# A change to a kernel

A Trainium2 kernel in raw Bass. Each change is traced through the code before it is run; then its result is given, and at the end why.

## The inputs

From the reference program:

~~~python
D_MODEL = 1024
BATCH = 1
SEQ = 512
DEPTH = 2
DEC_BATCH = 8
DEC_SEQ = 4
PAST_LEN = 512
PAGE_SIZE = 128
MIX_WIDTH = D_MODEL
W_A = MIX_WIDTH // 4
W_B = MIX_WIDTH // 4
W_C = MIX_WIDTH // 4
W_D = MIX_WIDTH - W_A - W_B - W_C
A_HEADS = 4
A_HEAD_DIM = W_A // A_HEADS
ROT_DIM = A_HEAD_DIM // 4
ROPE_THETA = 500000.0
IDX_HEADS = 4
IDX_DIM = 32
IDX_ROT_DIM = IDX_DIM // 4
TOPK_MAX = 256
Q_BLOCK = 128
B_HEAD = 64
B_HEADS = W_B // B_HEAD
DECAY_LORA = 32
AAA_LORA = 32
GATE_LORA = 64
B_PROJ = 3 * W_B + DECAY_LORA + AAA_LORA + GATE_LORA
LNX_EPS = 64e-5
C_CONV = 3
D_HEADS = 4
D_BLOCK = W_D // D_HEADS
D_CONV = 4
LRU_C = 8.0
N_EXPERTS = 16
N_GROUPS = 4
EXPERTS_PER_GROUP = N_EXPERTS // N_GROUPS
TOP_K_EXPERTS = 2
D_EXPERT = 256
LN_EPS = 1e-5
DEEPNORM_ALPHA = (2 * DEPTH) ** 0.25
DEEPNORM_BETA = (8 * DEPTH) ** -0.25
A_Q = 0
A_K = A_Q + W_A
A_V = A_K + W_A
A_QI = A_V + W_A
A_KI = A_QI + IDX_HEADS * IDX_DIM
A_WI = A_KI + IDX_DIM
A_END = A_WI + IDX_HEADS
~~~

The reference program's inputs, by name, type and shape:

~~~text
x_prompt: float32 [1, 512, 1024]
x_sample: float32 [8, 4, 1024]
cache_k: float32 [2, 40, 128, 4, 64]
cache_v: float32 [2, 40, 128, 4, 64]
cache_ik: float32 [2, 40, 128, 32]
page_table: int32 [8, 4]
state_rwkv: float32 [2, 8, 4, 64, 64]
state_rwkv_shift: float32 [2, 8, 1, 896]
state_conv_c: float32 [2, 8, 2, 256]
state_conv_d: float32 [2, 8, 3, 256]
state_lru: float32 [2, 8, 256]
w_in: float32 [2, 1024, 3108]
w_out: float32 [2, 1024, 1024]
idx_ln_g: float32 [2, 32]
idx_ln_b: float32 [2, 32]
rwkv_mu: float32 [2, 896]
rwkv_w0: float32 [2, 256]
rwkv_w2: float32 [2, 32, 256]
rwkv_a0: float32 [2, 256]
rwkv_a2: float32 [2, 32, 256]
rwkv_g2: float32 [2, 64, 256]
rwkv_kk: float32 [2, 256]
rwkv_ka: float32 [2, 256]
rwkv_rk: float32 [2, 4, 64]
rwkv_lnx_g: float32 [2, 256]
rwkv_lnx_b: float32 [2, 256]
convc_w: float32 [2, 3, 256]
convd_w: float32 [2, 4, 256]
convd_b: float32 [2, 256]
lru_gx_w: float32 [2, 4, 64, 64]
lru_gx_b: float32 [2, 256]
lru_ga_w: float32 [2, 4, 64, 64]
lru_ga_b: float32 [2, 256]
lru_lam: float32 [2, 256]
ln1_g: float32 [2, 1024]
ln1_b: float32 [2, 1024]
ln2_g: float32 [2, 1024]
ln2_b: float32 [2, 1024]
w_router: float32 [1024, 16]
router_bias: float32 [16]
moe_w_gate: float32 [2, 16, 1024, 256]
moe_w_up: float32 [2, 16, 1024, 256]
moe_w_down: float32 [2, 16, 256, 1024]
~~~

## The kernel

This version passes the check below. Parts that the changes do not touch are left out, as marked.

~~~python
from contextlib import ExitStack
import numpy as np
import concourse.bass as bass
from concourse import mybir
F32 = mybir.dt.float32
I32 = mybir.dt.int32
ALU = mybir.AluOpType
ACT = mybir.ActivationFunctionType
AX = mybir.AxisListType
DM = 1024
SEQ = 512
DEPTH = 2
# ... lines 13 to 17 left out
T = SEQ + NS
TP = SEQ + 64
P = 128
# ... lines 21 to 28 left out
NEXP, DEXP = 16, 256
BLOCKS = NEXP + 2 * T // P
# ... lines 31 to 54 left out
def constants():
# ... lines 56 to 99 left out
    put("reset", np.broadcast_to(reset, (P, TP)))
    put("ones", np.ones((P, 1)))
    put("group_order", np.broadcast_to(4.0 - np.arange(4), (P, 4)))
# ... lines 103 to 109 stand in the diff
    rows_mm=10, rows_copied=10, fm_mm=NCH, fm_copied=NCH, fm_used=NCH, rows_ready=1, rows_stored=96, lora_act=1, ki_var=1, ki_std=1,
    lam_abs=1, lam_exp=1, lam_sum=1, lam_log=1, job_mm=14, job_out=14, conv_done=2, kk_in=1, cum_ready=1, bonus_in=1,
    dz_ready=1, d_tanh=1, gelu_in=1, gelu_tanh=1, om_ready=1, om_sqrt=1, exps_ready=1, cols_ready=1, states_zeroed=1,
    rwc_v=24, rw_in=4, rw_mm=4 * RW_PE, rw_v=4 * RW_DVE, rw_a=4 * RW_ACT,
# ... lines 114 to 120 left out
    xg0_in=8 * BLOCKS, xg1_in=8 * BLOCKS, xgt_mm=BLOCKS, xgt_copied=BLOCKS, gu_mm=BLOCKS, silu_done=BLOCKS, h_ready=BLOCKS,
    ht_mm=BLOCKS, ht_copied=BLOCKS, down_mm=BLOCKS, y_copied_a=BLOCKS, y_copied_v=BLOCKS,
    y0_stored=8 * BLOCKS, y1_stored=8 * BLOCKS, yg0_in=32, yg1_in=32, yg2_in=32, yg3_in=32, yg4_in=32,
)
ONCE = ("const_in", "x_in", "zeroed", "zeros_out")
START = dict(mix_mm=1, rw_mm=1, xt_copied=1, h_ready=1, ln_done=5, xgt_copied=1, ht_copied=1,
             y_copied_a=1, y_copied_v=1, y0_stored=1, y1_stored=1, x_kept=1)
def nth(l, name, n):
    return l * PER_LAYER[name] + (n + START.get(name, 0))
ARENA = 52100
class Map:
    pass
def memory(arena):
    m = Map()
    end = 0
# ... lines 136 to 147 left out
    C0, WR0, X0, A0 = region(CONST_W), region(KC * NEXP + NEXP), region(5 * DM), region(5 * ACOLS)
# ... lines 149 to 156 left out
    m.w_router, m.router_bias = view(WR0, KC, NEXP), view(WR0 + KC * NEXP, NEXP)
# ... lines 158 to 161 left out
    m.ln = view(LN0, 2, DM)
# ... lines 163 to 168 left out
    m.gsig, m.gsel, m.gates = (view(SM0 + 84 + 80 * k, 5, NEXP) for k in range(3))
    m.g16 = [view(SM0 + 324 + 80 * k, 5, NEXP) for k in range(3)]
# ... lines 171 to 196 left out
    m.D, m.DT, m.E, m.D2, m.D2T, m.D4, m.D4T, m.X, m.XT_, m.FT, m.Zs = r[:11]
# ... lines 198 to 225 left out
    m.xgT, m.silu, m.h, m.hT = view(R4 + 2048, KC, P), view(R4 + 3072, DEXP), view(R4 + 3328, DEXP), view(R4 + 3584, 2, P)
    m.yg = view(R2, 5, 2, DM)
    m.before, m.all1 = view(YT0, P), view(YT0 + P, P)
    m.chosen, m.slot, m.hot_hi, m.hot_lo = (view(YT0 + 256 + 80 * k, 5, NEXP) for k in range(4))
    m.extra, m.extra_sum, m.shift_to, m.own = (view(YT0 + 576 + NEXP * k, NEXP) for k in range(4))
    m.beyond, m.count = view(YT0 + 640, 8, NEXP), view(YT0 + 768, 8)
    m.hi, m.lo, m.gate_hi, m.gate_lo = (view(YT0 + 776 + 5 * k, 5) for k in range(4))
    return m
def program(nc, din, dout):
# ... lines 235 to 245 stand in the diff
        @block.sync
        def _(sp):
            sync_program(sp, s, m, din, dout)
# ... lines 249 to 260 left out
def layer_of(ap, l):
    names = "abcdef"[:len(ap.shape) - 1]
    return ap[bass.ds(l, 1)].rearrange(f"z {' '.join(names)} -> (z {names[0]}) {' '.join(names[1:])}")
def sync_program(sp, s, m, din, dout):
# ... lines 265 to 272 left out
    with sp.Fori(0, DEPTH) as l:
# ... lines 274 to 277 left out
        for n in range(NCH):
# ... lines 279 to 281 left out
            if n == 2:
                for g in range(2):
                    for j in range(4):
                        for c in range(NPAGE):
                            b = (4 * g + j) * NPAGE + c
                            page = sp.value_load(pages[0:1, b:b + 1], min_val=0, max_val=NPHYS - 1)
                            sp.dma_start(m.ik[32 * j:32 * j + 32, g, PAGE * c:PAGE * c + PAGE],
                                         din["cache_ik"][bass.ds(l * NPHYS + page, 1)].rearrange("z d k -> d (z k)"))\
                                .then_inc(s["ik_in"], 16)
        sp.wait_ge(s["states_zeroed"], nth(l, "states_zeroed", 1))
        for q in range(2):
            for h in range(2):
                rows = slice(64 * h, 64 * h + 64)
                sp.dma_start(m.TB[rows, q, :, rows], layer_of(din["state_rwkv"], l)[64 * (2 * q + h):64 * (2 * q + h) + 64])\
                    .then_inc(s["state_in"], 16)
        sp.wait_ge(s["zeros_out"], 16 * BLOCKS // 2)
        sp.wait_ge(s["ln_done"], nth(l, "ln_done", 0))
        sp.dma_start(m.ln, layer_of(din["ln"], l * 2).partition_broadcast(P)).then_inc(s["ln_in"], 16)
        sp.wait_ge(s["rw_done"], nth(l, "rw_done", 1))
        for q in range(2):
            for h in range(2):
                rows = slice(64 * h, 64 * h + 64)
# ... lines 304 to 306 left out
        for g in range(2):
            with sp.Fori(0, 4) as j:
                for c in range(NPAGE):
                    page = sp.value_load(pages[0:1, bass.ds(j * NPAGE + (16 * g + c), 1)], min_val=0, max_val=NPHYS - 1)
                    if g and c == 0:
                        sp.wait_ge(s["state_out"], nth(l, "state_out", 128))
                    sp.dma_start(m.K[g][:, :, bass.ds(j, 1), PAGE * c:PAGE * c + PAGE],
                                 din["cache_k"][bass.ds(l * NPHYS + page, 1)].rearrange("z p q k -> p q z k"))\
# ... lines 315 to 317 left out
        def block_weights(k, expert, moe_in):
            sp.dma_start(m.w_gu[k], layer_of(din["w_gu"], l * NEXP + expert)).then_inc(moe_in, 16)
            sp.dma_start(m.w_dn[k], layer_of(din["w_dn"], l * NEXP + expert)).then_inc(moe_in, 16)
        def block_rows(k, block, xg_in):
            sp.dma_start(m.xg[k], m.rows_in.rearrange("(n p) d -> p n d", p=P)[:, bass.ds(block, 1), :]
                         .rearrange("p n d -> p (n d)")).then_inc(xg_in, 16)
# ... lines 324 to 326 left out
        for k, moe_in in enumerate((s["moe0_in"], s["moe1_in"])):
            block_weights(k, k, moe_in)
        sp.wait_ge(s["x_scattered"], nth(l, "x_scattered", 160))
        for k, xg_in in enumerate((s["xg0_in"], s["xg1_in"])):
            block_rows(k, k, xg_in)
        with sp.Fori(1, NEXP // 2) as e:
            for k, (moe_in, xg_in) in enumerate(((s["moe0_in"], s["xg0_in"]), (s["moe1_in"], s["xg1_in"]))):
# ... lines 334 to 345 stand in the diff
    def gain_and_bias(l, first):
        pool.wait_ge(s["ln_in"], nth(l, "ln_in", 16 + 16 * (first > 0)))
        for i in range(5):
            n = P if i < NT else NS
            pool.wait_ge(s["ln_mid"], nth(l, "ln_mid", first + i + 1))
            pool.tensor_tensor(m.x[0:n, i, :], m.x[0:n, i, :], m.ln[0:n, 0, :], ALU.mult)
            pool.drain()
            pool.tensor_tensor(m.x[0:n, i, :], m.x[0:n, i, :], m.ln[0:n, 1, :], ALU.add).then_inc(s["ln_done"], 1)
    for _ in range(5):
        pool.drain().then_inc(s["ln_done"], 1)
    pool.memset(m.ln, 0.0)
    pool.drain()
    pool.wait_ge(s["rows_mm"], 10)
    for n in range(BLOCKS // 2):
        pool.dma_start(m.rows_in.rearrange("(n p) d -> p n d", p=P)[:, 2 * n:2 * n + 2, :], m.ln).then_inc(s["zeros_out"], 16)
    with pool.Fori(0, DEPTH) as l:
        pool.wait_ge(s["rows_ready"], nth(l, "rows_ready", 1))
        for name, a, w in (("k", WA, WA), ("v", 2 * WA, WA), ("ik", C_KI, 32)):
            pool.dma_start(layer_of(dout[name + "_p"], l).rearrange("(i p) f -> p i f", p=P), m.A[:, 0:NT, a:a + w])\
                .then_inc(s["rows_stored"], 16)
# ... lines 366 to 371 left out
        for g in range(2):
            with pool.Fori(0, 4) as j:
                for c in range(NPAGE):
                    page = pool.value_load(m.pages[0:1, bass.ds(j * NPAGE + (16 * g + c), 1)], min_val=0, max_val=NPHYS - 1)
                    pool.dma_start(m.V[g][:, bass.ds(j, 1), c, :],
                                   din["cache_v"][bass.ds(l * NPHYS + page, 1)].rearrange("z k f -> k z f"))\
                        .then_inc((s["v0_in"], s["v1_in"])[g], 16)
        gain_and_bias(l, 0)
        pool.wait_ge(s["zeros_out"], 16 * BLOCKS // 2)
        pool.wait_ge(s["idx_ready"], nth(l, "idx_ready", 1))
        pool.tensor_tensor(m.turn, m.const("ones"), m.const("ones"), ALU.add)
        pool.drain()
        for i in range(5):
            n = P if i < NT else NS
            for k in range(2):
                pool.indirect_dma_start(m.rows_in, bass.IndirectOffsetOnAxis(ap=m.slots[0:n, k, i:i + 1], axis=0),
                                        m.x[0:n, i, :], None).then_inc(s["x_scattered"], 16)
        pool.wait_ge(s["y0_stored"], nth(l, "y0_stored", 8 * BLOCKS))
        pool.wait_ge(s["y1_stored"], nth(l, "y1_stored", 8 * BLOCKS))
        pool.tensor_tensor(m.turn, m.const("ones"), m.const("ones"), ALU.add)
        pool.drain()
        for i, yg_in in enumerate((s["yg0_in"], s["yg1_in"], s["yg2_in"], s["yg3_in"], s["yg4_in"])):
            n = P if i < NT else NS
            for k in range(2):
                pool.indirect_dma_start(m.yg[0:n, i, k, :], None, m.rows_out,
                                        bass.IndirectOffsetOnAxis(ap=m.slots[0:n, k, i:i + 1], axis=0)).then_inc(yg_in, 16)
# ... lines 398 to 402 left out
def tensor_program(pe, s, m, ps):
    ident = m.const("ident")
    chunks = [(0, SEQ), (SEQ, TP - SEQ)]
    def row_tile(i):
        return slice(i * P, i * P + (P if i < NT else NS))
    def row_projection(l):
        pe.wait_ge(s["wa_in"], nth(l, "wa_in", 16))
        for i in range(5):
            n = P if i < NT else NS
            for h, (a, w) in enumerate(((0, 512), (512, ACOLS - 512))):
# ... lines 413 to 475 left out
    def column_jobs(l):
# ... lines 477 to 495 left out
        for rows in (slice(0, 32), slice(32, 64)):
# ... lines 497 to 504 left out
    def rwkv_loop(l):
        with pe.Fori(0, 4) as g:
# ... lines 507 to 512 left out
                mm = pe.matmul(ps[:, 1, 128 * k:128 * k + 128], m.AE[:, k, :], m.BE[:, k, :], start=True, stop=True)
            mm.then_inc(s["rw_mm"], 1)
            for b, tile in ((4, m.BE), (5, m.KE), (6, m.VE)):
# ... lines 516 to 552 stand in the diff
                    o = ps[:, 4, 128 * p:128 * p + 128]
                    pe.matmul(o, m.Mak[:, k, :], m.VEt[:, k, :], start=True, stop=False)
                    mm = pe.matmul(o, m.AE[:, k, :], m.Tst[:, p, :], start=False, stop=True)
                mm.then_inc(s["rw_mm"], 1)
                pe.wait_ge(s["rwc_v"], nth(l, "rwc_v", g * 6 + 3 * c + 1))
                for p in range(2):
                    mm = pe.matmul(ps[:, 5, 128 * p:128 * p + 128], m.Zs[:, 2 * c + p, :], m.W[:, p, :], start=True, stop=True)
                mm.then_inc(s["rw_mm"], 1)
                pe.wait_ge(s["rwc_v"], nth(l, "rwc_v", g * 6 + 3 * c + 2))
                for p in range(2):
                    k = 2 * c + p
                    o = ps[:, 6, 128 * p:128 * p + 128]
                    pe.matmul(o, m.BEt[:, k, :], m.U[:, p, :], start=True, stop=False)
# ... lines 566 to 572 stand in the diff
                    pe.matmul(o, m.VEt[:, k, :], m.attn[:, 1, k, :], start=True, stop=False)
                    pe.matmul(o, m.U[:, p, :], m.attn[:, 0, k, :], start=False, stop=False)
                    mm = pe.matmul(o, m.Tst[:, p, :], m.RC[:, k, :], start=False, stop=True)
                mm.then_inc(s["rw_mm"], 1)
                pe.wait_ge(s["rwc_v"], nth(l, "rwc_v", g * 6 + 3 * c + 3))
    def rwkv_sample(l):
# ... lines 579 to 587 left out
        for b, tile in ((4, m.BE), (5, m.KE), (6, m.VE)):
            for k in range(2):
                mm = pe.transpose(ps[:, b, 128 * k:128 * k + 128], tile[:, k, :], ident)
        mm.then_inc(s["rws_mm"], 1)
        pe.wait_ge(s["rws_v"], nth(l, "rws_v", 1))
        for k in range(2):
            mm = pe.matmul(ps[:, 0, 128 * k:128 * k + 128], m.DT[:, k, :], m.D[:, k, :], start=True, stop=True)
        mm.then_inc(s["rws_mm"], 1)
        pe.wait_ge(s["rws_v"], nth(l, "rws_v", 2))
        for k in range(2):
            mm = pe.matmul(ps[:, 1, 128 * k:128 * k + 128], m.DT[:, k, :], m.X[:, k, :], start=True, stop=True)
# ... lines 599 to 608 left out
        for p in range(2):
            mm = pe.matmul(ps[:, 5, 128 * p:128 * p + 128], m.X[:, p, :], m.W[:, p, :], start=True, stop=True)
# ... lines 611 to 630 left out
        for step, src in enumerate((m.yb, m.y2)):
# ... lines 632 to 676 left out
    def sample_attention(l):
# ... lines 678 to 694 left out
        for g in range(2):
# ... lines 696 to 701 left out
            pe.transpose(ps[0:NS, 5, 0:P], m.s_lg[g][:, PAST:T], ident).then_inc(s["s_pt_mm"], 1)
# ... lines 703 to 740 left out
    def experts(l):
        pe.wait_ge(s["xt_copied"], nth(l, "xt_copied", 5))
        for i in range(5):
            n = P if i < NT else NS
            for c in range(KC):
                mm = pe.matmul(ps[0:n, 7, NEXP * i:NEXP * i + NEXP], m.xT[:, c, row_tile(i)], m.w_router[:, c, :],
# ... lines 747 to 749 left out
        for i in range(6):
            o = ps[:, 6, NEXP * i:NEXP * i + NEXP]
# ... lines 752 to 758 left out
        def rows_to_columns(e, k):
            pe.wait_ge((s["xg0_in"], s["xg1_in"])[k], nth(l, f"xg{k}_in", e * 16 + 16))
            pe.wait_ge(s["xgt_copied"], nth(l, "xgt_copied", e * 2 + k))
            for c in range(KC):
                mm = pe.transpose(ps[:, c // 4, P * (c % 4):P * (c % 4) + P], m.xg[k][:, P * c:P * c + P], ident)
            mm.then_inc(s["xgt_mm"], 1)
        def gate_and_up(e, k):
            pe.wait_ge((s["moe0_in"], s["moe1_in"])[k], nth(l, f"moe{k}_in", e * 32 + 32))
            pe.wait_ge(s["h_ready"], nth(l, "h_ready", e * 2 + k))
            pe.wait_ge(s["xgt_copied"], nth(l, "xgt_copied", e * 2 + (k + 1)))
            for c in range(KC):
                mm = pe.matmul(ps[:, 3, :], m.xgT[:, c, :], m.w_gu[k][:, c, :], start=c == 0, stop=c == KC - 1)
            mm.then_inc(s["gu_mm"], 1)
        def hidden_to_columns(e, k):
            pe.wait_ge(s["ht_copied"], nth(l, "ht_copied", e * 2 + k))
            pe.wait_ge(s["h_ready"], nth(l, "h_ready", e * 2 + (k + 1)))
            for f in range(2):
                mm = pe.transpose(ps[:, 2, P * f:P * f + P], m.h[:, P * f:P * f + P], ident)
            mm.then_inc(s["ht_mm"], 1)
        def down(e, k):
            pe.wait_ge(s["y_copied_a"], nth(l, "y_copied_a", e * 2 + k))
            pe.wait_ge(s["y_copied_v"], nth(l, "y_copied_v", e * 2 + k))
            pe.wait_ge(s["ht_copied"], nth(l, "ht_copied", e * 2 + (k + 1)))
            for h in range(2):
                for f in range(2):
                    mm = pe.matmul(ps[:, 5 + h, :], m.hT[:, f, :], m.w_dn[k][:, f, 512 * h:512 * h + 512],
                                   start=f == 0, stop=f == 1)
# ... lines 786 to 804 stand in the diff
    pe.wait_ge(s["const_in"], 64)
    pe.wait_ge(s["x_in"], 32)
    with pe.Fori(0, DEPTH) as l:
# ... lines 808 to 819 left out
def scalar_program(act, s, m, ps, dout):
    def copy(out, in_):
        return act.activation(out, in_, ACT.Copy)
    def seqs(ap):
        return ap.rearrange("p (b t) -> p b t", t=DS)
    def projections(l):
        for k in range(10):
# ... lines 827 to 830 left out
            copy(m.A[0:n, i, a:a + w], ps[0:n, k % 2, 0:w]).then_inc(s["rows_copied"], 1)
# ... lines 832 to 836 left out
        for n in range(NCH):
# ... lines 838 to 841 left out
            if n < 7:
                copy(shift[:, n, 0:1], ps[:, 2 + n % 2, SEQ - 1:SEQ])
                copy(shift[:, n, 1:9], sample[:, :, DS - 1])
            copy(m.fm_p[n % 4][:, 3:3 + SEQ], ps[:, 2 + n % 2, :])
            copy(m.fm_s[n % 4][:, :, 3:7], sample).then_inc(s["fm_copied"], 1)
# ... lines 847 to 892 left out
    def rwkv(l):
        with act.Fori(0, 4) as g:
            def mm(n):
                act.wait_ge(s["rw_mm"], nth(l, "rw_mm", g * RW_PE + n))
            mm(2)
# ... lines 898 to 909 stand in the diff
        for b, t in ((4, m.BEt), (5, m.KEt), (6, m.VEt)):
            ins = copy(t[:, 0:2, :].rearrange("p k n -> p (k n)"), ps[:, b, 0:256])
        ins.then_inc(s["rws_a"], 1)
        act.wait_ge(s["rws_mm"], nth(l, "rws_mm", 7))
        copy(m.yb[:, :, SEQ:TP], ps[:, 7, 0:128].rearrange("p (q t) -> p q t", q=2)).then_inc(s["rws_a"], 1)
# ... lines 915 to 941 left out
    def sample_indexer(l):
        act.wait_ge(s["s_idx_mm"], nth(l, "s_idx_mm", 1))
        copy(m.WB, ps[:, 7, 256:256 + 4 * NS].rearrange("p (h b t) -> p b h t", h=4, t=DS))
        dots = m.relu[0].rearrange("p (c j n) -> p c j n", j=4, n=16)
        for j, bank in enumerate((7, 0, 1, 6)):
            act.activation(dots[:, :, j, :], ps[:, bank, 0:P].rearrange("p (c n) -> p c n", n=16), ACT.Relu, scale=32 ** -0.5)
            ins = act.activation(m.relu_n[0:NS, j, :], ps[0:NS, bank, P:P + NS], ACT.Relu, scale=32 ** -0.5)
        ins.then_inc(s["s_relu"], 1)
    def sample_scores(l):
        act.wait_ge(s["s_tr_mm"], nth(l, "s_tr_mm", 1))
        copy(m.score[3][0:NS, 0:PAST], ps[0:NS, 0, :]).then_inc(s["s_score"], 1)
    def attention(l):
# ... lines 954 to 959 left out
        def turned(i):
            for h in range(4):
                act.wait_ge(s["pt_mm"], nth(l, "pt_mm", 4 * i + h + 1))
                copy(m.pT[i % 2][:, h, 0:P * (i + 1)], ps[:, 4 + h % 2, 0:P * (i + 1)]).then_inc(s["pt_copied"], 1)
# ... lines 964 to 973 left out
        for g in range(2):
            act.wait_ge(s["s_lg_mm"], nth(l, "s_lg_mm", g + 1))
            copy(m.s_lg[g][:, 0:PAST], ps[:, 2 - 2 * g, :])
            copy(m.s_lg[g][:, PAST:T], ps[:, 3 - 2 * g, 0:NS]).then_inc(s["s_lg"], 1)
# ... lines 978 to 981 left out
        for g in range(2):
            act.wait_ge(s["s_pt_mm"], nth(l, "s_pt_mm", g + 1))
            copy(m.s_pT[g], ps[:, 4, :])
            copy(m.s_pTn[g][0:NS, :], ps[0:NS, 5, 0:P]).then_inc(s["s_pt"], 1)
# ... lines 986 to 991 left out
    def norm(l, first):
# ... lines 993 to 1000 left out
        for i in range(5):
            n = P if i < NT else NS
            act.wait_ge(s["xt_mm"], nth(l, "xt_mm", first + i + 1))
            for h in range(2):
                ins = copy(m.xT[:, 4 * h:4 * h + 4, P * i:P * i + n], ps[:, 4 + h, 0:4 * n].rearrange("p (c t) -> p c t", c=4))
# ... lines 1006 to 1011 left out
    def experts(l):
        act.wait_ge(s["router_mm"], nth(l, "router_mm", 1))
        act.activation(m.gsig[:, 0:NT, :], ps[:, 7, 0:NT * NEXP].rearrange("p (i e) -> p i e", e=NEXP), ACT.Sigmoid)
        act.activation(m.gsig[0:NS, NT, :], ps[0:NS, 7, NT * NEXP:5 * NEXP], ACT.Sigmoid).then_inc(s["router_sig"], 1)
        def columns_of_rows(e, k):
            act.wait_ge(s["xgt_mm"], nth(l, "xgt_mm", e * 2 + (k + 1)))
            copy(m.xgT.rearrange("p (h c) n -> p h (c n)", h=2), ps[:, 0:2, :]).then_inc(s["xgt_copied"], 1)
        def silu(e, k):
            act.wait_ge(s["h_ready"], nth(l, "h_ready", e * 2 + k))
            act.wait_ge(s["gu_mm"], nth(l, "gu_mm", e * 2 + (k + 1)))
            act.activation(m.silu, ps[:, 3, 0:DEXP], ACT.Silu).then_inc(s["silu_done"], 1)
        def rows_back(e, k):
            act.wait_ge((s["y0_stored"], s["y1_stored"])[k], nth(l, f"y{k}_stored", e * 16))
            act.wait_ge(s["down_mm"], nth(l, "down_mm", e * 2 + (k + 1)))
            copy(m.y[k][:, 0:512], ps[:, 5, :]).then_inc(s["y_copied_a"], 1)
        def store(e, k):
            act.wait_ge(s["y_copied_a"], nth(l, "y_copied_a", e * 2 + (k + 1)))
            act.wait_ge(s["y_copied_v"], nth(l, "y_copied_v", e * 2 + (k + 1)))
            act.dma_start(m.rows_out.rearrange("(n p) d -> p n d", p=P)[:, bass.ds(e * 2 + k, 1), :]
# ... lines 1031 to 1049 stand in the diff
    act.wait_ge(s["zeroed"], 1)
    with act.Fori(0, DEPTH) as l:
        softplus_steps(l)
# ... lines 1053 to 1059 left out
def vector_program(dve, s, m, ps):
    tt, ts, stt = dve.tensor_tensor, dve.tensor_scalar, dve.scalar_tensor_tensor
    mul, add, sub = ALU.mult, ALU.add, ALU.subtract
    ident = m.const("ident")
# ... lines 1064 to 1067 left out
    def softplus(l):
        L = m.lam
        stt(L[0], m.param("lam"), -1.0, m.param("lam"), mul, ALU.max).then_inc(s["lam_abs"], 1)
        ts(L[7], m.param("lam"), -1.0, 0.0, mul, ALU.max)
        ts(m.omka, m.param("ka"), -1.0, 1.0, mul, add)
        dve.wait_ge(s["lam_exp"], nth(l, "lam_exp", 1))
        ts(L[2], L[1], 1.0, None, add).then_inc(s["lam_sum"], 1)
        dve.wait_ge(s["lam_log"], nth(l, "lam_log", 1))
        ts(L[4], L[2], 1.0, None, ALU.is_equal)
# ... lines 1077 to 1087 left out
        ts(L[6], L[6], 8.0, None, mul)
# ... lines 1089 to 1096 left out
    def row_stage(l):
# ... lines 1098 to 1107 left out
        dve.tensor_reduce(m.kist[1], m.ki_2, AX.X, add).then_inc(s["ki_var"], 1)
# ... lines 1109 to 1215 left out
    def column_math(l):
# ... lines 1217 to 1281 left out
        ts(m.bv, m.bv, 1e-12, None, ALU.max)
# ... lines 1283 to 1291 left out
    def chunk_inputs(at, n):
        def chunks(t, rows):
            return t[rows, :, at].rearrange("p q (c t) -> p c q t", t=CH)
        def four(t):
            return t.rearrange("p (c q) n -> p c q n", q=2)[:, 0:n]
        r, v = m.Z[:, 0:2, :], m.Z[:, 4:6, :]
        for h in range(2):
            rows = slice(64 * h, 64 * h + 64)
            for c in range(n):
                def cut(t):
                    return chunks(t, rows)[:, c]
                def put(t):
                    return four(t)[rows, c, :, rows]
# ... lines 1305 to 1308 left out
        everyone = slice(0, P)
        for c in range(n):
            tt(four(m.RC)[:, c], chunks(r, everyone)[:, c], chunks(m.ec, everyone)[:, c], mul)
    def flat(t, n=4):
        return t[:, 0:n, :].rearrange("p k n -> p (k n)")
    def mask(out, bank, name, n, sem=None):
        w = CONST[name][1]
        k = 8 if w == CH else n
        ins = tt(out, ps[:, bank, 0:k * w].rearrange("p (k n) -> p k n", n=w),
# ... lines 1318 to 1324 stand in the diff
            dve.drain()
            mm(0)
            chunk_inputs(bass.ds(g * (2 * CH), 2 * CH), 2)
            for c in range(2):
                dve.tensor_copy(m.pc[:, c, :], m.ec[:, :, bass.ds(g * (2 * CH) + (c * CH + CH - 1), 1)]
# ... lines 1330 to 1332 left out
            mask(m.D, 0, "strict_near", 4).then_inc(s["rw_v"], 1)
            mask(m.DT, 1, "strict_near_t", 4).then_inc(s["rw_v"], 1)
# ... lines 1335 to 1365 stand in the diff
        chunk_inputs(slice(SEQ, TP), 1)
        dve.drain()
# ... lines 1368 to 1377 left out
        mask(m.D[:, 0:2], 0, "s_strict", 2)
        mask(m.DT[:, 0:2], 1, "s_strict_t", 2)
        mask(m.Mak[:, 0:2], 2, "s_strict", 2)
        for a in range(2):
            tt(m.attn[:, a, 0:2, :], ps[:, 3, 256 * a:256 * a + 128].rearrange("p (k n) -> p k n", n=CH),
               m.const("s_incl").unsqueeze(1).broadcast_to([P, 2, CH]), mul)
        dve.drain().then_inc(s["rws_v"], 1)
        dve.wait_ge(s["rws_mm"], nth(l, "rws_mm", 3))
        tt(m.X[:, 0:2], ps[:, 0, 0:256].rearrange("p (k n) -> p k n", n=P), ident.unsqueeze(1).broadcast_to([P, 2, P]), add)\
# ... lines 1387 to 1389 left out
        tt(m.X[:, 0:2], ps[:, 1, 0:256].rearrange("p (k n) -> p k n", n=P), m.X[:, 0:2], add).then_inc(s["rws_v"], 1)
        dve.wait_ge(s["rws_mm"], nth(l, "rws_mm", 5))
        dve.tensor_copy(flat(m.W, 2), ps[:, 4, 0:256]).then_inc(s["rws_v"], 1)
        dve.wait_ge(s["rws_mm"], nth(l, "rws_mm", 6))
        dve.tensor_copy(flat(m.U, 2), ps[:, 5, 0:256]).then_inc(s["rws_v"], 1)
        ec = m.ec[:, :, SEQ:T].rearrange("p q (b t) -> p q b t", t=DS)
        own = m.const("s_rows").unsqueeze(2).broadcast_to([P, DB, P])
        for p in range(2):
# ... lines 1398 to 1401 left out
            tt(m.UEb, m.U[:, p, :].unsqueeze(1).broadcast_to([P, DB, P]), own, mul)
            tt(m.VEb, m.VEt[:, p, :].unsqueeze(1).broadcast_to([P, DB, P]), own, mul)
# ... lines 1404 to 1515 left out
    def attention(l):
# ... lines 1517 to 1523 left out
        def masked(i):
# ... lines 1525 to 1530 left out
            tt(x, ps[:, 0:4, 0:w], bias.unsqueeze(1).broadcast_to([P, 4, w]), add).then_inc(s["lg_taken"], 1)
            dve.drain()
            dve.tensor_reduce(m.nmax[i % 2], x, AX.X, ALU.max, negate=True).then_inc(s["lg_ready"], 1)
        def normed(i):
# ... lines 1535 to 1539 left out
            tt(x, x, m.rsum[i % 2].unsqueeze(2).broadcast_to([P, 4, w]), mul).then_inc(s["p_ready"], 1)
# ... lines 1541 to 1547 left out
        for g in range(2):
            dve.wait_ge(s["s_lg"], nth(l, "s_lg", g + 1))
            dve.tensor_reduce(m.nmax[g][:, 0:1], m.s_lg[g], AX.X, ALU.max, negate=True).then_inc(s["s_max"], 1)
        for g in range(2):
# ... lines 1552 to 1554 left out
            ts(m.s_lg[g], m.s_lg[g], m.rsum[g][:, 0:1], None, mul).then_inc(s["s_p"], 1)
    def norm(l, first, residual):
# ... lines 1557 to 1573 left out
        def scale(i):
# ... lines 1575 to 1578 left out
            ts(m.x[0:n, i, :], m.x[0:n, i, :], m.mv[i % 2][0:n, 0:1], m.std[i % 2][0:n], sub, mul).then_inc(s["ln_mid"], 1)
# ... lines 1580 to 1585 left out
    def router(l):
# ... lines 1587 to 1641 left out
        tt(m.gates, a, m.g1[2].unsqueeze(2).broadcast_to([P, 5, NEXP]), mul)
    def dispatch(l):
        order = m.const("expert_order")
        dve.wait_ge(s["slots_mm"], nth(l, "slots_mm", 1))
        pos = ps[:, 6, 0:5 * NEXP].rearrange("p (i e) -> p i e", e=NEXP)
        total = ps[:, 6, 5 * NEXP:6 * NEXP]
        ts(m.extra, total, float(P), None, ALU.is_gt)
        for k in range(2, -(-T // P)):
            dve.drain()
            stt(m.extra, total, float(P * k), m.extra, ALU.is_gt, add)
        dve.drain()
        dve.tensor_tensor_scan(m.extra_sum, m.const("ones").broadcast_to([P, NEXP]), m.extra, 0.0, mul, add)
        ts(m.own, order, -float(P), float(P * NEXP), mul, add)
        dve.drain()
        tt(m.shift_to, m.extra_sum, m.extra, sub)
        dve.drain()
        ts(m.shift_to, m.shift_to, float(NEXP - 1), float(P), add, mul)
        dve.drain()
        tt(m.shift_to, m.shift_to, m.own, sub)
        ts(m.slot, pos, float(P), None, ALU.is_ge)
        dve.drain()
        tt(m.slot, m.slot, m.shift_to.unsqueeze(1).broadcast_to([P, 5, NEXP]), mul)
# ... lines 1664 to 1666 left out
        tt(m.slot, m.slot, m.own.unsqueeze(1).broadcast_to([P, 5, NEXP]), add)
# ... lines 1668 to 1670 left out
        dve.tensor_reduce(m.hi, m.slot, AX.X, ALU.max)
        dve.tensor_reduce(m.lo, m.slot, AX.X, add)
        dve.drain()
        tt(m.lo, m.lo, m.hi, sub)
        tt(m.hot_hi, m.slot, m.hi.unsqueeze(2).broadcast_to([P, 5, NEXP]), ALU.is_equal)
        dve.drain()
        tt(m.hot_lo, m.slot, m.lo.unsqueeze(2).broadcast_to([P, 5, NEXP]), ALU.is_equal)
        tt(m.hot_hi, m.hot_hi, m.gates, mul)
        ts(m.slots[:, 0, :], m.hi, -1.0, None, add)
# ... lines 1680 to 1685 stand in the diff
        dve.drain()
        dve.tensor_reduce(m.gate_lo, m.hot_lo, AX.X, add)
        ts(m.beyond[0:1], m.beyond[0:1], float(NEXP), None, ALU.is_le)
        dve.drain()
        dve.tensor_reduce(m.count[0:1], m.beyond[0:1], AX.X, add)
        dve.drain()
        ts(m.extra_expert, m.count[0:1], float(NEXP - 1), None, ALU.min)
        dve.drain().then_inc(s["idx_ready"], 1)
    def experts(l):
# ... lines 1695 to 1699 left out
        for i in range(5):
            n = P if i < NT else NS
            ts(m.x[0:n, i, :], m.x[0:n, i, :], ALPHA, None, mul)
        def hidden(e, k):
            dve.wait_ge(s["silu_done"], nth(l, "silu_done", e * 2 + (k + 1)))
            tt(m.h, m.silu, ps[:, 3, DEXP:2 * DEXP], mul).then_inc(s["h_ready"], 1)
        def hidden_columns(e, k):
            dve.wait_ge(s["ht_mm"], nth(l, "ht_mm", e * 2 + (k + 1)))
            dve.tensor_copy(m.hT.rearrange("p f n -> p (f n)"), ps[:, 2, 0:DEXP]).then_inc(s["ht_copied"], 1)
        def rows_back(e, k):
            dve.wait_ge((s["y0_stored"], s["y1_stored"])[k], nth(l, f"y{k}_stored", e * 16))
# ... lines 1711 to 1727 stand in the diff
    for name in ("h_ready", "ht_copied", "y_copied_v"):
        dve.drain().then_inc(s[name], 1)
    dve.wait_ge(s["const_in"], 64)
    with dve.Fori(0, DEPTH) as l:
# ... lines 1732 to 1833 left out
    sp = o["state_p"].reshape(L, 1, 4, 64, 64).transpose(0, 1, 2, 4, 3)
# ... lines 1835 to 1842 left out
~~~

## The check

Each version is built for the chip and then run in the instruction-level simulator with its race detector on. The run must end, and the outputs must be finite and agree with the reference within bounds. A version can fail by a data race, a semaphore race, a deadlock, NaN or inf, wrong values, a read of memory that it has not written, or a refusal by the build. The simulator fills memory that was never written with NaN and refuses most reads of bytes that still belong to an earlier tile.

## Change 1, to the kernel above

~~~diff
--- before.py
+++ after.py
@@ -103,7 +103,7 @@
     put("expert_order", np.broadcast_to(16.0 - np.arange(16), (P, 16)))
     put("eps", np.broadcast_to(np.array([1e-5, 64e-5], np.float32), (P, 2)))
     return c
-RW_PE, RW_DVE, RW_ACT = 21, 16, 5
+RW_PE, RW_DVE, RW_ACT = 34, 23, 11
 PER_LAYER = dict(
     params_in=16, wa_in=16, wf0_in=96, wf1_in=96, wf2_in=80, ln_in=32, ik_in=16 * DB * NPAGE, k0_in=8 * DB * NPAGE, k1_in=8 * DB * NPAGE, v0_in=8 * DB * NPAGE, v1_in=8 * DB * NPAGE,
     state_in=64, wout_in=16, moe0_in=16 * BLOCKS, moe1_in=16 * BLOCKS,
@@ -235,11 +235,12 @@
     with ExitStack() as ctx:
         arena = ctx.enter_context(nc.sbuf_tensor("arena", [P, ARENA], F32))
         pages = ctx.enter_context(nc.sbuf_tensor("pages", [1, DB * NPAGE], I32))
-        ints = ctx.enter_context(nc.sbuf_tensor("ints", [P, 18], I32))
+        ints = ctx.enter_context(nc.sbuf_tensor("ints", [P, 19], I32))
         ps = ctx.enter_context(nc.psum_tensor("ps", [P, 8, 512], F32))
         s = {name: ctx.enter_context(nc.semaphore(name)) for name in (*PER_LAYER, *ONCE)}
         m = memory(arena)
         m.pages, m.slots, m.extra_expert = pages, ints[:, 0:10].rearrange("p (k i) -> p k i", k=2), ints[0:1, 10:18]
+        m.extra_blocks = ints[0:1, 18:19]
         m.rows_in = nc.dram_tensor("rows_in", (BLOCKS * P, DM), F32, kind="Internal").ap()
         m.rows_out = nc.dram_tensor("rows_out", (BLOCKS * P, DM), F32, kind="Internal").ap()
         block = ctx.enter_context(nc.Block())
@@ -334,12 +335,19 @@
                 sp.wait_ge(s["down_mm"], nth(l, "down_mm", e * 2 + (k - 1)))
                 block_rows(k, e * 2 + k, xg_in)
                 block_weights(k, e * 2 + k, moe_in)
+        extra = sp.value_load(m.extra_blocks, min_val=0, max_val=BLOCKS - NEXP)
         with sp.Fori(0, (BLOCKS - NEXP) // 2) as e:
-            for k, (moe_in, xg_in) in enumerate(((s["moe0_in"], s["xg0_in"]), (s["moe1_in"], s["xg1_in"]))):
-                expert = sp.value_load(m.extra_expert[0:1, bass.ds(e * 2 + k, 1)], min_val=0, max_val=NEXP - 1)
-                sp.wait_ge(s["down_mm"], nth(l, "down_mm", e * 2 + (NEXP + k - 1)))
-                block_rows(k, e * 2 + (NEXP + k), xg_in)
-                block_weights(k, expert, moe_in)
+            with sp.If(extra > e * 2):
+                for k, (moe_in, xg_in) in enumerate(((s["moe0_in"], s["xg0_in"]), (s["moe1_in"], s["xg1_in"]))):
+                    expert = sp.value_load(m.extra_expert[0:1, bass.ds(e * 2 + k, 1)], min_val=0, max_val=NEXP - 1)
+                    sp.wait_ge(s["down_mm"], nth(l, "down_mm", e * 2 + (NEXP + k - 1)))
+                    block_rows(k, e * 2 + (NEXP + k), xg_in)
+                    block_weights(k, expert, moe_in)
+            with sp.If(extra <= e * 2):
+                sp.drain().then_inc(s["xg0_in"], 16)
+                sp.drain().then_inc(s["xg1_in"], 16)
+                sp.drain().then_inc(s["moe0_in"], 32)
+                sp.drain().then_inc(s["moe1_in"], 32)
         sp.wait_ge(s["ln_done"], nth(l, "ln_done", 5))
         sp.dma_start(m.ln, layer_of(din["ln"], l * 2 + 1).partition_broadcast(P)).then_inc(s["ln_in"], 16)
 def pool_program(pool, s, m, din, dout):
@@ -516,37 +524,46 @@
                 for k in range(4):
                     mm = pe.transpose(ps[:, b, 128 * k:128 * k + 128], tile[:, k, :], ident)
             mm.then_inc(s["rw_mm"], 1)
-            def four(bank, lhsT, rhs):
-                for k in range(4):
-                    mm = pe.matmul(ps[:, bank, 128 * k:128 * k + 128], lhsT[:, k, :], rhs[:, k, :], start=True, stop=True)
+            def two(c, bank, lhsT, rhs):
+                for p in range(2):
+                    k = 2 * c + p
+                    mm = pe.matmul(ps[:, 4 * c + bank, 128 * p:128 * p + 128], lhsT[:, k, :], rhs[:, k, :], start=True, stop=True)
                 mm.then_inc(s["rw_mm"], 1)
             pe.wait_ge(s["rw_v"], nth(l, "rw_v", g * RW_DVE + 5))
-            for bank, lhsT, rhs in ((0, m.DT, m.D), (1, m.D, m.DT)):
-                four(bank, lhsT, rhs)
-            pe.wait_ge(s["rw_v"], nth(l, "rw_v", g * RW_DVE + 7))
-            for bank, lhsT, rhs in ((2, m.D2T, m.D2), (3, m.D2, m.D2T)):
-                four(bank, lhsT, rhs)
-            pe.wait_ge(s["rw_v"], nth(l, "rw_v", g * RW_DVE + 9))
-            four(0, m.D4T, m.D4)
-            pe.wait_ge(s["rw_v"], nth(l, "rw_v", g * RW_DVE + 10))
-            four(1, m.D4T, m.X)
-            pe.wait_ge(s["rw_v"], nth(l, "rw_v", g * RW_DVE + 11))
-            four(2, m.D2T, m.X)
-            pe.wait_ge(s["rw_v"], nth(l, "rw_v", g * RW_DVE + 12))
-            four(3, m.DT, m.X)
-            pe.wait_ge(s["rw_v"], nth(l, "rw_v", g * RW_DVE + 13))
-            for k in range(4):
-                mm = pe.transpose(ps[:, 0, 128 * k:128 * k + 128], m.X[:, k, :], ident)
-            mm.then_inc(s["rw_mm"], 1)
-            pe.wait_ge(s["rw_a"], nth(l, "rw_a", g * RW_ACT + 2))
-            four(1, m.E, m.XT_)
-            pe.wait_ge(s["rw_a"], nth(l, "rw_a", g * RW_ACT + 3))
-            four(2, m.FT, m.X)
-            pe.wait_ge(s["rw_v"], nth(l, "rw_v", g * RW_DVE + 14))
-            four(3, m.FT, m.Zs)
-            pe.wait_ge(s["rw_v"], nth(l, "rw_v", g * RW_DVE + 15))
-            four(0, m.FT, m.Zs)
-            pe.wait_ge(s["rw_v"], nth(l, "rw_v", g * RW_DVE + 16))
+            for c in range(2):
+                if c:
+                    pe.wait_ge(s["rw_a"], nth(l, "rw_a", g * RW_ACT + 1))
+                two(c, 0, m.DT, m.D)
+                two(c, 1, m.D, m.DT)
+            for c in range(2):
+                pe.wait_ge(s["rw_v"], nth(l, "rw_v", g * RW_DVE + 6 + c))
+                pe.wait_ge(s["rw_a"], nth(l, "rw_a", g * RW_ACT + 2 + c))
+                two(c, 2, m.D2T, m.D2)
+                two(c, 3, m.D2, m.D2T)
+            for c in range(2):
+                pe.wait_ge(s["rw_v"], nth(l, "rw_v", g * RW_DVE + 8 + c))
+                pe.wait_ge(s["rw_a"], nth(l, "rw_a", g * RW_ACT + 4 + c))
+                two(c, 0, m.D4T, m.D4)
+            for step, lhsT in enumerate((m.D4T, m.D2T, m.DT)):
+                for c in range(2):
+                    pe.wait_ge(s["rw_v"], nth(l, "rw_v", g * RW_DVE + 10 + 2 * step + c))
+                    two(c, 1 + step, lhsT, m.X)
+            for c in range(2):
+                pe.wait_ge(s["rw_v"], nth(l, "rw_v", g * RW_DVE + 16 + c))
+                for p in range(2):
+                    mm = pe.transpose(ps[:, 4 * c, 128 * p:128 * p + 128], m.X[:, 2 * c + p, :], ident)
+                mm.then_inc(s["rw_mm"], 1)
+            for c in range(2):
+                pe.wait_ge(s["rw_a"], nth(l, "rw_a", g * RW_ACT + 6 + c))
+                two(c, 1, m.E, m.XT_)
+            for c in range(2):
+                pe.wait_ge(s["rw_a"], nth(l, "rw_a", g * RW_ACT + 8 + c))
+                two(c, 2, m.FT, m.X)
+            for step in range(2):
+                for c in range(2):
+                    pe.wait_ge(s["rw_v"], nth(l, "rw_v", g * RW_DVE + 18 + 2 * step + c))
+                    two(c, (3, 0)[step], m.FT, m.Zs)
+            pe.wait_ge(s["rw_v"], nth(l, "rw_v", g * RW_DVE + 23))
             for c in range(2):
                 for p in range(2):
                     k = 2 * c + p
@@ -566,7 +583,7 @@
                     pe.matmul(o, m.KEt[:, k, :], m.VEt[:, k, :], start=False, stop=False)
                     pe.matmul(o, ident, m.Tst[:, p, :], start=False, stop=True)
                 if c:
-                    pe.wait_ge(s["rw_a"], nth(l, "rw_a", g * RW_ACT + 4))
+                    pe.wait_ge(s["rw_a"], nth(l, "rw_a", g * RW_ACT + 10))
                 for p in range(2):
                     k = 2 * c + p
                     o = ps[:, 7, 64 * p:64 * p + 64]
@@ -786,19 +803,35 @@
             mm.then_inc(s["down_mm"], 1)
         rows_to_columns(0, 0)
         gate_and_up(0, 0)
-        with pe.Fori(0, BLOCKS // 2 - 1) as e:
+        with pe.Fori(0, NEXP // 2 - 1) as e:
             for k in range(2):
                 rows_to_columns(e + k, 1 - k)
                 hidden_to_columns(e, k)
                 down(e, k)
                 gate_and_up(e + k, 1 - k)
-        e = BLOCKS // 2 - 1
+        e = NEXP // 2 - 1
         rows_to_columns(e, 1)
         hidden_to_columns(e, 0)
         down(e, 0)
         gate_and_up(e, 1)
         hidden_to_columns(e, 1)
         down(e, 1)
+        extra = pe.value_load(m.extra_blocks, min_val=0, max_val=BLOCKS - NEXP)
+        with pe.Fori(NEXP // 2, BLOCKS // 2) as e:
+            with pe.If(extra > e * 2 - NEXP):
+                rows_to_columns(e, 0)
+                gate_and_up(e, 0)
+                rows_to_columns(e, 1)
+                hidden_to_columns(e, 0)
+                down(e, 0)
+                gate_and_up(e, 1)
+                hidden_to_columns(e, 1)
+                down(e, 1)
+            with pe.If(extra <= e * 2 - NEXP):
+                pe.drain().then_inc(s["xgt_mm"], 2)
+                pe.drain().then_inc(s["gu_mm"], 2)
+                pe.drain().then_inc(s["ht_mm"], 2)
+                pe.drain().then_inc(s["down_mm"], 2)
         transposes_of_x(l, 5)
     pe.drain().then_inc(s["mix_mm"], 1)
     pe.drain().then_inc(s["rw_mm"], 1)
@@ -898,12 +931,16 @@
             for b, t in ((4, m.BEt), (5, m.KEt), (6, m.VEt)):
                 ins = copy(t.rearrange("p k n -> p (k n)"), ps[:, b, :])
             ins.then_inc(s["rw_a"], 1)
-            mm(11)
-            copy(m.XT_.rearrange("p k n -> p (k n)"), ps[:, 0, :]).then_inc(s["rw_a"], 1)
-            mm(12)
-            copy(m.FT.rearrange("p k n -> p (k n)"), ps[:, 1, :]).then_inc(s["rw_a"], 1)
+            def turned(n, bank, t):
+                for c in range(2):
+                    mm(n[c])
+                    copy(t[:, 2 * c:2 * c + 2, :].rearrange("p k n -> p (k n)"), ps[:, 4 * c + bank, 0:2 * P]).then_inc(s["rw_a"], 1)
+            turned((4, 6), 1, m.D2T)
+            turned((8, 10), 3, m.D4T)
+            turned((19, 20), 0, m.XT_)
+            turned((21, 22), 1, m.FT)
             for c in range(2):
-                mm(18 + 3 * c)
+                mm(31 + 3 * c)
                 copy(m.yb[:, :, bass.ds(g * (2 * CH) + c * CH, CH)], ps[:, 7, 0:128].rearrange("p (q t) -> p q t", q=2))\
                     .then_inc(s["rw_a"], 1)
         act.wait_ge(s["rws_mm"], nth(l, "rws_mm", 2))
@@ -1031,19 +1068,36 @@
                           .rearrange("p n d -> p (n d)"), m.y[k]).then_inc((s["y0_stored"], s["y1_stored"])[k], 16)
         columns_of_rows(0, 0)
         silu(0, 0)
-        with act.Fori(0, BLOCKS // 2 - 1) as e:
+        with act.Fori(0, NEXP // 2 - 1) as e:
             for k in range(2):
                 columns_of_rows(e + k, 1 - k)
                 rows_back(e, k)
                 silu(e + k, 1 - k)
                 store(e, k)
-        e = BLOCKS // 2 - 1
+        e = NEXP // 2 - 1
         columns_of_rows(e, 1)
         rows_back(e, 0)
         silu(e, 1)
         store(e, 0)
         rows_back(e, 1)
         store(e, 1)
+        extra = act.value_load(m.extra_blocks, min_val=0, max_val=BLOCKS - NEXP)
+        with act.Fori(NEXP // 2, BLOCKS // 2) as e:
+            with act.If(extra > e * 2 - NEXP):
+                columns_of_rows(e, 0)
+                silu(e, 0)
+                columns_of_rows(e, 1)
+                rows_back(e, 0)
+                silu(e, 1)
+                store(e, 0)
+                rows_back(e, 1)
+                store(e, 1)
+            with act.If(extra <= e * 2 - NEXP):
+                act.drain().then_inc(s["xgt_copied"], 2)
+                act.drain().then_inc(s["silu_done"], 2)
+                act.drain().then_inc(s["y_copied_a"], 2)
+                act.drain().then_inc(s["y0_stored"], 16)
+                act.drain().then_inc(s["y1_stored"], 16)
     for name in ("xt_copied", "xgt_copied", "y_copied_a", "y0_stored", "y1_stored", "x_kept"):
         act.drain().then_inc(s[name], 1)
     act.wait_ge(s["const_in"], 64)
@@ -1318,7 +1372,7 @@
                  m.const(name).unsqueeze(1).broadcast_to([P, k, w]), mul)
         return ins
     def rwkv_loop(l):
-        eye = ident.unsqueeze(1).broadcast_to([P, 4, P])
+        eye = ident.unsqueeze(1).broadcast_to([P, 2, P])
         with dve.Fori(0, 4) as g:
             def mm(n):
                 dve.wait_ge(s["rw_mm"], nth(l, "rw_mm", g * RW_PE + n))
@@ -1335,31 +1389,31 @@
             mask(m.E, 0, "strict_far", 4).then_inc(s["rw_v"], 1)
             mask(m.Mak, 2, "strict", 4).then_inc(s["rw_v"], 1)
             mask(m.attn.rearrange("p a k t -> p (a k) t"), 3, "incl", 4).then_inc(s["rw_v"], 1)
-            mm(3)
-            dve.tensor_copy(flat(m.D2), ps[:, 0, :]).then_inc(s["rw_v"], 1)
-            mm(4)
-            dve.tensor_copy(flat(m.D2T), ps[:, 1, :]).then_inc(s["rw_v"], 1)
-            mm(5)
-            dve.tensor_copy(flat(m.D4), ps[:, 2, :]).then_inc(s["rw_v"], 1)
-            mm(6)
-            dve.tensor_copy(flat(m.D4T), ps[:, 3, :]).then_inc(s["rw_v"], 1)
+            for n, bank, to in (((3, 5), 0, m.D2), ((7, 9), 2, m.D4)):
+                for c in range(2):
+                    mm(n[c])
+                    dve.tensor_copy(to[:, 2 * c:2 * c + 2, :].rearrange("p k n -> p (k n)"), ps[:, 4 * c + bank, 0:2 * P])\
+                        .then_inc(s["rw_v"], 1)
             def grow(n, bank, to, plus):
                 dve.drain()
-                mm(n)
-                tt(to, ps[:, bank, :].rearrange("p (k n) -> p k n", n=P), plus, add).then_inc(s["rw_v"], 1)
-            grow(7, 0, m.X, eye)
-            grow(8, 1, m.X, m.X)
-            grow(9, 2, m.X, m.X)
-            grow(10, 3, m.X, m.X)
-            grow(13, 2, m.Zs, m.X)
-            grow(14, 3, m.Zs, m.X)
-            grow(15, 0, m.Zs, m.X)
+                for c in range(2):
+                    mm(n + c)
+                    k = slice(2 * c, 2 * c + 2)
+                    tt(to[:, k, :], ps[:, 4 * c + bank, 0:2 * P].rearrange("p (k n) -> p k n", n=P),
+                       eye if plus is None else plus[:, k, :], add).then_inc(s["rw_v"], 1)
+            grow(11, 0, m.X, None)
+            grow(13, 1, m.X, m.X)
+            grow(15, 2, m.X, m.X)
+            grow(17, 3, m.X, m.X)
+            grow(23, 2, m.Zs, m.X)
+            grow(25, 3, m.Zs, m.X)
+            grow(27, 0, m.Zs, m.X)
             for c in range(2):
-                mm(16 + 3 * c)
+                mm(29 + 3 * c)
                 dve.tensor_copy(flat(m.W, 2), ps[:, 4, 0:256]).then_inc(s["rwc_v"], 1)
-                mm(17 + 3 * c)
+                mm(30 + 3 * c)
                 dve.tensor_copy(flat(m.U, 2), ps[:, 5, 0:256]).then_inc(s["rwc_v"], 1)
-                mm(18 + 3 * c)
+                mm(31 + 3 * c)
                 tt(m.Tst, ps[:, 6, 0:256].rearrange("p (q n) -> p q n", n=P),
                    m.pc[:, c, :].unsqueeze(2).broadcast_to([P, 2, P]), mul).then_inc(s["rwc_v"], 1)
     def rwkv_sample(l):
@@ -1680,6 +1734,7 @@
         ts(m.slots[:, 1, :], m.lo, -1.0, None, add)
         dve.drain()
         tt(m.hot_lo, m.hot_lo, m.gates, mul)
+        ts(m.extra_blocks, m.extra_sum[0:1, NEXP - 1:NEXP], 0.0, None, add)
         dve.tensor_reduce(m.gate_hi, m.hot_hi, AX.X, add)
         tt(m.beyond[0:1], m.extra_sum[0:1].unsqueeze(1).broadcast_to([1, 8, NEXP]),
            order[0:1, 0:8].unsqueeze(2).broadcast_to([1, 8, NEXP]), add)
@@ -1711,17 +1766,28 @@
             dve.wait_ge(s["down_mm"], nth(l, "down_mm", e * 2 + (k + 1)))
             dve.tensor_copy(m.y[k][:, 512:DM], ps[:, 6, :]).then_inc(s["y_copied_v"], 1)
         hidden(0, 0)
-        with dve.Fori(0, BLOCKS // 2 - 1) as e:
+        with dve.Fori(0, NEXP // 2 - 1) as e:
             for k in range(2):
                 hidden_columns(e, k)
                 rows_back(e, k)
                 hidden(e + k, 1 - k)
-        e = BLOCKS // 2 - 1
+        e = NEXP // 2 - 1
         hidden_columns(e, 0)
         rows_back(e, 0)
         hidden(e, 1)
         hidden_columns(e, 1)
         rows_back(e, 1)
+        extra = dve.value_load(m.extra_blocks, min_val=0, max_val=BLOCKS - NEXP)
+        with dve.Fori(NEXP // 2, BLOCKS // 2) as e:
+            with dve.If(extra > e * 2 - NEXP):
+                for k in range(2):
+                    hidden(e, k)
+                    hidden_columns(e, k)
+                    rows_back(e, k)
+            with dve.If(extra <= e * 2 - NEXP):
+                dve.drain().then_inc(s["h_ready"], 2)
+                dve.drain().then_inc(s["ht_copied"], 2)
+                dve.drain().then_inc(s["y_copied_v"], 2)
     dve.memset(m.A[:, NT, :], 0.0)
     dve.memset(m.gsig[:, NT, :], 1.0)
     dve.drain().then_inc(s["zeroed"], 1)
~~~

### Trace

1. The diff, hunk by hunk.
 - `RW_PE, RW_DVE, RW_ACT` become 34, 23, 11.
 - `ints` grows to 19 columns, and `m.extra_blocks` is column 18 on partition 0.
 - sync: the extra-block loop is split into an `If` and a skip branch of drains on `xg0_in`, `xg1_in`, `moe0_in`, `moe1_in`.
 - tensor, rwkv: `four` becomes `two(c, bank, ...)`, with banks `4*c+bank` and new waits on `rw_v` and `rw_a`; the yb wait becomes 10.
 - tensor, experts: the pipelined loop covers `NEXP // 2` pairs, then a guarded loop with skip drains on `xgt_mm`, `gu_mm`, `ht_mm`, `down_mm`.
 - scalar: four `turned` pairs; experts split the same way, with skip drains on `xgt_copied`, `silu_done`, `y_copied_a`, `y0_stored`, `y1_stored`.
 - vector: D2/D4 copies and `grow` per half; `extra_blocks` written in `dispatch`; experts split, with skips on `h_ready`, `ht_copied`, `y_copied_v`.

2. PE increments in rwkv. Two precede the wait on `rw_v` 5, since the old `four` results began at `mm(3)`. D·D gives 3 and 4 (c=0), 5 and 6 (c=1). D4 and D4T give 7, 8, 9, 10. The E formation, `two(c, 0, m.D4T, m.D4)`, gives 11, 12. Three X steps give 13 to 18, transposes 19, 20, F 21, 22, then 23, 24 and 25 to 28. The tail adds 6 for 34. DVE waits 3/5, 7/9, 11, 13, 15, 17, 23, 25, 27, 29 match, as do ACT waits (4,6), (8,10), (19,20), (21,22), 31 and 34.

3. DVE increments: 5 masks, D2 6-7, D4 8-9, then seven grows of two give 10 to 23. PE waits 6+c, 8+c, 10+2·step+c, 16+c, 18+2·step+c and 23 each name the right write. ACT: 1, then D2T 2-3, D4T 4-5, XT 6-7, FT 8-9, yb 10-11. PE waits 2+c, 4+c, 6+c, 8+c and 10 agree.

4. Do the new upper banks collide? Banks 4, 5, 6 hold BEt/KEt/VEt until ACT's increment 1; PE waits for `g * RW_ACT + 1` before c=1. Bank 7 held the previous group's last yb, copied by ACT at its count 11, earlier than the next group's 1 on the same ACT stream. Bank 5 is rewritten by `m.E, m.XT_` (c=1) after D2T left at `rw_a` 3 and after the X step's bank-5 read at `rw_v` 13. Bank 4's last grow read is `rw_v` 23, and W is written only after that. Writers of bank 0 for c=0 and readers of bank 4 for c=1 use different banks. The split into halves closes.

5. In-place X: `grow(13, 1, m.X, m.X)` for c=0 writes k=0,1 after `mm(13)`, the matmul that read those columns. PE may then be reading k=2,3 for c=1, which is disjoint. Between successive grows `dve.drain()` separates the same-engine read and write.

6. Is `extra_blocks` ready? `m.extra_sum[0:1, NEXP - 1:NEXP]` was written by the scan, with drains after it; the fp32 to int32 write into SBUF matches how `m.slots` is made. `dve.drain().then_inc(s["idx_ready"], 1)` follows. Sync loads it after waiting on `x_scattered` 160, whose DMAs Pool issues after `idx_ready`. PE and ACT load it after block 15's work, which depends on scattered rows. Who writes and before whom is covered.

7. Trip counts. NS is 8·4 = 32, so T = 544 and BLOCKS = 16 + 1088//128 = 24. The extra loops make 4 trips. The total per layer on `xg1_in` is 192: 12 trips of 16, skipped or not. Totals for `moe1_in` are 12·32 = 384. The skip amounts 2, 16 and 32 balance every constant on each engine.

8. y stores: can ACT's `drain().then_inc(s["y0_stored"], 16)` let a reader through early? The run trips are a prefix, as `extra` is compared with a growing `e * 2`. After the last run trip nobody waits for an intermediate y value. DVE's wait for e·16 precedes its `y_copied_v`, which ACT's store needed before reaching the skip. Pool waits for the full 8·BLOCKS plus start, met only with every DMA counted. That one is closed by the total.

9. Can the same happen on the sync side? Its skip branch holds only:
 `sp.drain().then_inc(s["xg0_in"], 16)`, `... xg1_in, 16`, `... moe0_in, 32`, `... moe1_in, 32`.
 The removed guard for a skipped trip is `sp.wait_ge(s["down_mm"], ...)`; nothing replaces it. Run layer 0 with extra = 0. In the last normal trip, e=7, k=1, sync waits for `down_mm` 14, then issues rows of block 15 and its two weight loads, on `xg1_in` (from 112 to 128) and `moe1_in` (from 224 to 256). These are DMAs; the Trainium skill's DMA page says completion comes from each engine's increments after its data lands, and only the full count of one's own transfer means all data is there. It also warns that increments of another source sharing the semaphore can fill the count.

10. Sync next loads `extra` = 0 and runs trip 0 of the skip. The drain waits for the issuing engine, not for the 16 DMA engines; no printed line waits for `moe1_in` or `xg1_in` on sync. So `xg1_in` gains 16 at once: 112 + 16 = 128 while block 15's rows may have landed nowhere. `moe1_in` gains 32: 224 + 32 = 256. Trips 1 to 3 add more.

11. PE: `rows_to_columns(7, 1)` waits for `e * 16 + 16` = 128 on `xg1_in`, and `gate_and_up(7, 1)` waits for `e * 32 + 32` = 256 on `moe1_in`. Either the DMAs or the drains can meet these. PE is near block 14 when sync issues, so the wait is still ahead of it. The weights are 1024·512·4 = 2 MiB plus 1 MiB, several microseconds of transfer at about 436 GB/s, while four drain trips are short. PE would read `m.xg[1]` and `m.w_gu[1]` while they are being written.

12. Could the skip be absent? It needs 7 or 8 extra blocks in every layer. With 1088 assignments over 16 experts, `extra` near 8 would need nearly all rows in very few experts, and it counts only full blocks above 128. At least the last trip is skipped on any ordinary routing, and then the last run trip's DMAs are raced in the same way.

13. Remaining: the skip drains of PE, ACT and DVE (`gu_mm`, `h_ready` and so on) have no printed wait after them inside the layer that means an earlier, unfinished item, because their engine instructions precede the drain. The next layer's counts start from full totals.

14. Weighing: the rwkv split balances. The sync skip branch increments DMA semaphores with DMAs of the previous trip in flight, and PE's waits of 128 and 256 can be met by either. It arises in layer 0 on ordinary routing. The resulting buffer read is a data race too, but the mixed increments come first, on the semaphore itself. The forecast is a semaphore race on `xg1_in`/`moe1_in` (or the `0` pair).

Verdict before the run: it fails with a semaphore race (chance of passing: 5 in 100).

### Result

The version failed with a semaphore race.

~~~text
SemaphoreRace: SP (I-1248) increments semaphore 113:moe0_in from 256 to 288 and is not ordered after PE (I-3495)'s wait for it >= 256, which can be met by SP (I-1116) (incremented it to 240), SP (I-1121) (incremented it to 256) and also by this update: on hardware the wait may pass after either.
~~~

## Trying a fix

Steps 9 to 11 found this fault; the message reports it on `moe0_in`: block 14's two weight DMAs reach 240 and 256, and the first skip drain reaches 288. All four drains share the slip. One `down_mm` wait ahead of them orders them after PE's waits.

~~~diff
--- before.py
+++ after.py
@@ -345,4 +345,5 @@
                     block_weights(k, expert, moe_in)
             with sp.If(extra <= e * 2):
+                sp.wait_ge(s["down_mm"], nth(l, "down_mm", e * 2 + NEXP))
                 sp.drain().then_inc(s["xg0_in"], 16)
                 sp.drain().then_inc(s["xg1_in"], 16)
~~~

At trip e, `down_mm` at e * 2 + NEXP means PE finished every earlier block, so its waits on all four semaphores have passed. PE supplies the count from run blocks or its own skip drains, which wait for nothing from sync, so no deadlock follows. Totals stay unchanged. ACT's drains on `y0_stored` and `y1_stored` already follow DVE's waits through `y_copied_v`. The remaining risk is a fault in layer 1 or in left-out lines. Chance of passing: 87 in 100.

The patched version passed the check.

The run confirms the forecast: with one added wait all four skip drains pass the check, and no second fault shows; the patched version was not run on a chip. The patch cures the fault, since each drain now follows PE's wait on the same semaphore. It keeps the skip and gives up only that sync runs ahead of PE there, as the removed unconditional waits already prevented. No other printed place needs mending. "All four drains share the slip" is too wide for the run shown, where trip 0 was skipped. Sync had waited for `down_mm` 14, and PE reaches that count in `down(6, 1)`, after its wait for `xg0_in` 128 in `rows_to_columns(7, 0)`. So the first drain on `xg0_in` was already ordered, and the other three were not. The drain on `xg0_in` is exposed only when the skip follows a trip of extra blocks that ran, because sync's last `down_mm` wait in such a trip precedes PE's `rows_to_columns(e, 0)`.

## Why change 1 failed

By the Trainium skill's DMA page, issuing a DMA is not its completion, and another DMA's increments on a shared semaphore can fill a count that a wait meant for landed data. A drain's increment can fill it in the same way. Where a wait counts DMA increments, an increment that it does not count is safe only when it is ordered after that wait or after the increments that it counted.

Before the change, every later increment came from a DMA issued after the unconditional `sp.wait_ge(s["down_mm"], nth(l, "down_mm", e * 2 + (NEXP + k - 1)))`, which placed it behind PE's wait for the earlier block.

A chip would be exposed too: PE could multiply by `m.w_gu[0]` while its 2 MiB load is still landing (not run).

The trace in hindsight. Steps 9 to 11 decided it: no `down_mm` wait in the skip branch, loads in flight, and PE waits that either source can meet. They worked the numbers for the pair of block 15; the message names `moe0_in`, on which block 14's weights arrive and which step 14 held only in brackets, by the same mechanism one block earlier. The other semaphore in those brackets, `xg0_in`, was not exposed when trip 0 was skipped.

Step 2 is wrong to call `two(c, 0, m.D4T, m.D4)` the formation of E: `m.E` comes from the mask `strict_far`, and this product goes into `m.X` through `grow(11, 0, m.X, None)`. Its counts 11 and 12 are right.

Step 12 is false in "it counts only full blocks above 128": `ts(m.extra, total, float(P), None, ALU.is_gt)` already counts one extra block at 129 rows. Its claim that `extra` near 8 needs nearly all rows in very few experts is false as well: eight experts with 129 rows each, 1032 of the 1088 assignments, give 8. The conclusion that some trip is skipped does not need it, though it rested on assumed routing. The message settles that a skip increment was executed.

The first run stopped at this race and left the rwkv counts of steps 2 to 5 in layer 1 and step 8's closing of the y stores open. The patched version ran to the end with those lines unchanged, which agrees with both.

To carry over. When a branch replaces skipped DMAs by plain increments to keep semaphore totals, check each increment against every wait on that semaphore that does not count it: it must be ordered after that wait, or after the increments which that wait counts; where the counted increments come from DMAs that sync or scalar issued, a drain on the issuing engine shows neither, since it does not show that earlier DMAs have landed.
